# A change to a kernel

A Trainium2 kernel in raw Bass. Each change is traced through the code before it is run; then its result is given, and at the end why.

## The inputs

From the reference program:

~~~python
D_MODEL = 1024
BATCH = 1
SEQ = 512
DEPTH = 4
N_MIXERS = 3
N_A = (DEPTH + 2) // 3
N_B = (DEPTH + 1) // 3
N_C = DEPTH // 3
RMS_EPS = 1e-6
LN_EPS = 1e-5
ROPE_THETA = 10000.0
D_FF = -(-8 * D_MODEL // (3 * 256)) * 256
GM_CHUNK = 128
GM_WIDTH = 2 * D_MODEL
GM_GROUPS = 8
NSA_HEADS = 16
NSA_KV_GROUPS = 4
NSA_HPG = NSA_HEADS // NSA_KV_GROUPS
NSA_HEAD_DIM = D_MODEL // NSA_HEADS
NSA_KV = NSA_KV_GROUPS * NSA_HEAD_DIM
CMP_LEN = 32
CMP_STRIDE = 16
CMP_HIDDEN = 4 * NSA_HEAD_DIM
SEL_LEN = 64
N_SELECT = 8
WIN = 512
NSA_Q_BLOCK = 64
NSA_IN = NSA_HEADS * NSA_HEAD_DIM + 6 * NSA_KV + 3 * NSA_HEADS
RET_HEADS = 4
RET_QK_DIM = D_MODEL // RET_HEADS
RET_V_DIM = 2 * RET_QK_DIM
RET_CHUNK = 128
RET_IN = 2 * RET_HEADS * RET_QK_DIM + 2 * RET_HEADS * RET_V_DIM
kernel_name = "hybrid_gmlp_nsa_retention_trunk"
_drawn_inputs = setup_inputs
def setup_inputs(seed: int = 0) -> dict:
    key = jax.random.key(seed)
    ks = jax.random.split(key, 24)
    f32 = jnp.float32
    def dense(k, shape, fan_in):
        return jax.random.normal(k, shape, f32) * (fan_in ** -0.5)
    def gain(k, shape):
        return 1.0 + 0.05 * jax.random.normal(k, shape, f32)
    x = jax.random.normal(ks[0], (BATCH, SEQ, D_MODEL), f32)
    offs = jax.random.randint(ks[1], (BATCH, 1), 0, 4096, dtype=jnp.int32)
    positions = (offs + jnp.arange(SEQ, dtype=jnp.int32)[None, :]).astype(jnp.int32)
    return {
        "x": x,
        "positions": positions,
        "norm_g": gain(ks[2], (DEPTH, 4, D_MODEL)),
        "ffn_w_gate": dense(ks[3], (DEPTH, D_MODEL, D_FF), D_MODEL),
        "ffn_w_up": dense(ks[4], (DEPTH, D_MODEL, D_FF), D_MODEL),
        "ffn_w_down": dense(ks[5], (DEPTH, D_FF, D_MODEL), D_FF),
        "gm_w_in": dense(ks[6], (N_A, D_MODEL, 2 * GM_WIDTH), D_MODEL),
        "gm_ln_g": gain(ks[7], (N_A, GM_WIDTH)),
        "gm_ln_b": 0.02 * jax.random.normal(ks[8], (N_A, GM_WIDTH), f32),
        "gm_w_s": dense(ks[9], (N_A, GM_GROUPS, GM_CHUNK, GM_CHUNK), GM_CHUNK),
        "gm_b_s": 1.0 + 0.1 * jax.random.normal(ks[10], (N_A, GM_GROUPS, GM_CHUNK), f32),
        "gm_w_out": dense(ks[11], (N_A, GM_WIDTH, D_MODEL), GM_WIDTH),
        "nsa_w_in": dense(ks[12], (N_B, D_MODEL, NSA_IN), D_MODEL),
        "nsa_cmp_pe": 0.1 * jax.random.normal(ks[13], (N_B, 2, CMP_LEN, NSA_HEAD_DIM), f32),
        "nsa_cmp_w1": dense(ks[14], (N_B, 2, CMP_LEN * NSA_HEAD_DIM, CMP_HIDDEN), CMP_LEN * NSA_HEAD_DIM),
        "nsa_cmp_w2": dense(ks[15], (N_B, 2, CMP_HIDDEN, NSA_HEAD_DIM), CMP_HIDDEN),
        "nsa_w_out": dense(ks[16], (N_B, NSA_HEADS * NSA_HEAD_DIM, D_MODEL), NSA_HEADS * NSA_HEAD_DIM),
        "ret_w_in": dense(ks[17], (N_C, D_MODEL, RET_IN), D_MODEL),
        "ret_gn_g": gain(ks[18], (N_C, RET_HEADS * RET_V_DIM)),
        "ret_w_out": dense(ks[19], (N_C, RET_HEADS * RET_V_DIM, D_MODEL), RET_HEADS * RET_V_DIM),
    }
def setup_inputs(seed=0):
    import zlib
    import numpy as np
    out = dict(_drawn_inputs(seed))
    spreads = {}
    factors = {'gm_ln_b': 4.012}
    for name, (base, spread) in spreads.items():
        noise = np.random.default_rng([zlib.crc32(name.encode()), seed]).standard_normal(out[name].shape)
        drawn = base * np.exp(spread * noise) if base else spread * noise
        out[name] = __import__('jax').numpy.asarray(drawn.astype(out[name].dtype))
    for name, factor in factors.items():
        out[name] = (out[name] * factor).astype(out[name].dtype)
    return out
~~~

## The kernel

This version passes the check below. Parts that the changes do not touch are left out, as marked.

~~~python
from contextlib import ExitStack
import numpy as np
import concourse.bass as bass
from concourse import mybir
P = 128
SEQ = 512
D_MODEL = 1024
DT = D_MODEL // P
CH = SEQ // P
D_FF = 2816
FT = D_FF // P
KMAX = 8
# ... lines 13 to 18 left out
ROPE_THETA = 10000.0
# ... lines 20 to 28 left out
HD = 64
# ... lines 30 to 36 left out
R_QK = 256
R_V = 512
# ... lines 39 to 54 left out
NSA_UNITS = ([(m * P, "q") for m in range(8)] + [(1024 + m * P, "kc") for m in range(2)] + [(1280 + m * P, "vc") for m in range(2)]
# ... lines 56 to 62 left out
def nth(u, kinds):
    return sum(kind in kinds for _, kind in NSA_UNITS[:u])
ROPED = ("q", "ks", "kw")
VALUES = ("vs", "vw", "gate")
# ... lines 67 to 89 left out
        kind = layer % 3
        L = {"layer": layer, "kind": kind, "z": z[kind]}
# ... lines 92 to 109 left out
def build(nc, x, positions, norm_g, ffn_w_gate, ffn_w_up, ffn_w_down,
# ... lines 111 to 115 left out
    with ctx:
        at = [(nc.sbuf_base + 63) // 64 * 64]
        def place(name, shape, dt=f32, offset=None):
            size = int(np.prod(shape[1:])) * 4
            if offset is None:
                offset = at[0]
                at[0] += size
            return nc.alloc_sbuf_tensor_at(name, shape, dt, offset=offset)
        h = place("h", [P, DT, SEQ])
        a_hi = place("a_hi", [P, DT, SEQ], f32r)
        off_lo = at[0]
# ... lines 127 to 131 left out
        B = at[0]
        at[0] += 2 * FT * SEQ * 4
        work = place("work", [P, 6, SEQ])
        off_sq = at[0]
# ... lines 136 to 140 left out
        gain = place("gain", [P, 16, DT])
        lnp = place("lnp", [P, 112])
        r4 = place("r4", [P, 8])
        rows = place("rows", [P, P])
# ... lines 145 to 151 stand in the diff
        hid_hi = place("hid_hi", [P, FT, SEQ], f32r, B)
        hid_lo = place("hid_lo", [P, FT, SEQ], f32r, B + 44 * KB)
        x_tok = place("x_tok", [P, CH, D_MODEL], f32, B)
        y_tok = place("y_tok", [P, CH, D_MODEL], f32, B)
# ... lines 156 to 183 left out
        t_sin = place("t_sin", [P, SEQ], f32, off_a + 12 * KB)
# ... lines 185 to 193 left out
        n_sin = place("n_sin", [P, SEQ], f32, B + 60 * KB)
# ... lines 195 to 202 left out
        perm = place("perm", [P, P], f32, B + 71 * KB)
# ... lines 204 to 219 left out
        tr = psum("tr", 2)
# ... lines 221 to 224 left out
        names = """id_in params cols_done gain_ready ones_ready x_in_a x_in_b x_tr h_init
            half_done f_sq7 f_left f_all h_part stat_r
            hi_done lo_done unit_done acc_free f_sq ss_sum stat_f stat_h stat_rd root_done r_ready
            r4_ready r_spread f_scaled h_new a_hi_done h_sq a_lo_done
            silu_done hid_mul hid_hi_done hid_lo_done
            v_mm gelu_done v_stat v_agg var_rd var_root rstd_ready
            ws_in bs_in ws_masked ws_tr ws_t_done ws_sum_mm ws_sum_done
            vn_done mix_done bt_done xb_done pm_done g_hi_done g_lo_done
            freq_in pos_in tab_moved tab_in trig_step trig_ready sin_done rope_out rv_tr rv_done rs_done ro_done
            o_sum r_mean_mm r_mu_ready ro_cen ro_sq ro_csum r_var_mm r_var_rd r_root r_sd_ready ry_done rg_done y_hi_done y_lo_done
            n_tab_in w1k_in w1v_in n_zero rot_done rope_t n_rope kd_dup kc_done nv_tr nv_done sig_done gt_done mask_r
            stg_ready cmp_mm h1_done kcmp_mm kcmp_x kcmp_rot kcmp_done vcmp_mm vblk_done
            sc_even sc_mm sm_done pexp pc_done pc_tr pc_t pvc_mm ocmp_done dve_step
            s_mm max_done exp_done t_mm pt_done pv_mm rs_inv o_rd o_add ot_tr o_hi_done o_lo_done
            y_tr y_sb stored""".split()
        s = {n: sem(n) for n in names}
        (id_in, params, cols_done, gain_ready, ones_ready, x_in_a, x_in_b, x_tr, h_init,
         half_done, f_sq7, f_left, f_all, h_part, stat_r,
         hi_done, lo_done, unit_done, acc_free, f_sq, ss_sum, stat_f, stat_h, stat_rd, root_done, r_ready,
         r4_ready, r_spread, f_scaled, h_new, a_hi_done, h_sq, a_lo_done,
         silu_done, hid_mul, hid_hi_done, hid_lo_done,
         v_mm, gelu_done, v_stat, v_agg, var_rd, var_root, rstd_ready,
         ws_in, bs_in, ws_masked, ws_tr, ws_t_done, ws_sum_mm, ws_sum_done,
         vn_done, mix_done, bt_done, xb_done, pm_done, g_hi_done, g_lo_done,
         freq_in, pos_in, tab_moved, tab_in, trig_step, trig_ready, sin_done, rope_out, rv_tr, rv_done, rs_done, ro_done,
         o_sum, r_mean_mm, r_mu_ready, ro_cen, ro_sq, ro_csum, r_var_mm, r_var_rd, r_root, r_sd_ready, ry_done, rg_done, y_hi_done, y_lo_done,
         n_tab_in, w1k_in, w1v_in, n_zero, rot_done, rope_t, n_rope, kd_dup, kc_done, nv_tr, nv_done, sig_done, gt_done, mask_r,
         stg_ready, cmp_mm, h1_done, kcmp_mm, kcmp_x, kcmp_rot, kcmp_done, vcmp_mm, vblk_done,
         sc_even, sc_mm, sm_done, pexp, pc_done, pc_tr, pc_t, pvc_mm, ocmp_done, dve_step,
         s_mm, max_done, exp_done, t_mm, pt_done, pv_mm, rs_inv, o_rd, o_add, ot_tr, o_hi_done, o_lo_done,
         y_tr, y_sb, stored) = [s[n] for n in names]
        def tile(ap, k):
            return ap[k] if isinstance(ap, list) else ap[:, k, :]
        def wide(w, slot):
# ... lines 259 to 274 left out
        def squares_of(t):
            return sq[:, t // 2, half(t % 2)] if t < 4 else work[:, t // 2 - 2, half(t % 2)]
        def side_of(hd):
            return slice(HD * (hd % 2), HD * (hd % 2) + HD)
# ... lines 279 to 282 left out
        def _(sp):
# ... lines 284 to 299 left out
            for L in PL:
# ... lines 301 to 318 left out
                if L["kind"] == 1:
                    for u, (c0, _) in enumerate(NSA_UNITS):
                        load(L["n_in"] + u, (L["n_in"] + u) % SLOTS, nsa_w_in[z, :, c0:c0 + P], DT)
                        if u == ENTRY + 1:
                            sp.wait_ge(a_lo_done, 2 * DT * (L["b_in"] + 1))
                            sp.dma_start(perm[:, :], c_perm).then_inc(n_tab_in, 16)
                            sp.dma_start(causal[:, :], c_causal).then_inc(n_tab_in, 16)
                            sp.dma_start(cmp_bias[:, :, :], c_cmp_bias).then_inc(n_tab_in, 16)
                            sp.dma_start(cmp_keep[:, :, :], c_cmp_keep).then_inc(n_tab_in, 16)
                            for br in range(2):
                                for side in range(2 - br):
                                    sp.dma_start(w2[:, br, :, side * HD:(side + 1) * HD],
                                                 nsa_cmp_w2[z, br].rearrange("(k p) n -> p k n", p=P)).then_inc(n_tab_in, 16)
                    stream(L["n_out"], 2, 4, lambda i, j: cols(nsa_w_out[z], 0, D_MODEL, i * (4 * P) + j * P), ONE)
                if L["kind"] == 2:
                    def ret_in(i, j):
                        base, width = [(0, R_QK), (1024, R_QK), (2048, R_V), (4096, R_V)][[0, 0, 1, 1, 2, 2, 2, 2, 3, 3, 3, 3][j]]
# ... lines 336 to 348 left out
        def _(pe):
# ... lines 350 to 353 left out
            def entry(b):
                n0, o0 = stage_start(b)
                units = [((n0 + j) % SLOTS, (o0 + j) % BANKS) for j in range(ENTRY)]
                wait(pe, acc_free, o0 + ENTRY - BANKS)
# ... lines 358 to 380 left out
                wait(pe, acc_free, o0 + ENTRY - BANKS + 1)
# ... lines 382 to 390 left out
            def value_entry(L):
# ... lines 392 to 395 left out
                wait(pe, acc_free, o0 - 1)
# ... lines 397 to 457 left out
            def tail(b, kts, rhs_hi, rhs_lo):
# ... lines 459 to 461 left out
                for hf in range(2):
                    dst = acc[:, (o0 - 1) % BANKS, half(0)] if hf == 0 else tr[:, 0, half(1)]
                    for kk, (t, k) in enumerate(steps):
                        slot = (n7 + t) % SLOTS
                        if hf == 0 and k == 0:
                            pe.wait_ge(lo_done, n7 + t + 1)
                            if t == 0:
                                wait(pe, acc_free, o0 - BANKS)
# ... lines 470 to 491 left out
            def piece(n0, o0, G, j, k, rhs_hi, rhs_lo):
                slot, bank, kk = (n0 + j) % SLOTS, (o0 + j // G) % BANKS, (j % G) * KMAX + k
                if k == 0:
                    pe.wait_ge(lo_done, n0 + j + 1)
                    if j % G == 0:
                        wait(pe, acc_free, o0 + j // G - BANKS + 1)
# ... lines 498 to 501 left out
            def dense(n0, o0, iters, U, kts, rhs_hi, rhs_lo, peel_first=0, after=None, entry_of=None, begun=0, operand=None, tail_of=None):
# ... lines 503 to 506 left out
                def step(i):
                    for j in range(U):
# ... lines 509 to 520 left out
                        if t == 0:
                            wait(pe, acc_free, i * oU + (o0 + j // G - BANKS + 1))
# ... lines 523 to 533 left out
            def gmlp(L):
# ... lines 535 to 537 left out
                for grp in range(1, VAL_GROUPS):
# ... lines 539 to 551 left out
                    if grp == 1:
                        pe.wait_ge(ws_masked, z + 1)
                        for g in range(GM_GROUPS):
                            last = pe.transpose(tr[:, g // 4, (g % 4) * P:(g % 4 + 1) * P], ws_raw[:, g, :], ident[:, :])
# ... lines 556 to 562 left out
                def mix(m):
# ... lines 564 to 566 left out
                    for c in range(CH):
                        last = pe.matmul(tr[:, m % 2, c * P:(c + 1) * P], gvt[:, c, m * P:(m + 1) * P], ws_t[:, m // 2, :], start=True, stop=True)
                    last.then_inc(mix_done, 1)
                for j in range(M):
# ... lines 571 to 574 left out
                    else:
                        pe.wait_ge(acc_free, o0 + j - BANKS + 1)
# ... lines 577 to 586 left out
                        mix(M - 2)
                    if m == 5:
                        mix(M - 1)
            def attention(L):
                n0, o0 = L["n_in"], L["o_in"]
# ... lines 592 to 599 stand in the diff
                for u in range(len(NSA_UNITS) + 1):
                    if u < len(NSA_UNITS):
                        slot, bank = (n0 + u) % SLOTS, (o0 + u) % BANKS
                        if u == 0:
                            entry(L["b_in"])
                        elif u > ENTRY:
                            pe.wait_ge(lo_done, n0 + u + 1)
                            wait(pe, acc_free, o0 + u - BANKS + 1)
                            for k in range(DT):
                                last = product(acc[:, bank, :], w_hi[:, slot, k, :], w_lo[:, slot, k, :],
                                               a_hi[:, k, :], a_lo[:, k, :], k == 0, k == DT - 1)
                            last.then_inc(unit_done, 1)
                    v = u - 1
                    if v < 0:
# ... lines 614 to 624 stand in the diff
                        bank_read(v - 2)
                        for c in range(CH):
                            last = pe.transpose(tr[:, v % 2, c * P:(c + 1) * P], work[:, v % 2, c * P:(c + 1) * P], ident[:, :])
                        last.then_inc(nv_tr, 1)
                pe.wait_ge(acc_free, o0 + len(NSA_UNITS))
                for br in range(2):
                    pe.wait_ge(w1v_in if br else w1k_in, 16)
# ... lines 632 to 638 left out
                pe.wait_ge(rope_t, 12)
                pe.wait_ge(nv_done, 5)
                for hh in range(2):
                    last = pe.matmul(tr[:, 0, 0:G_NSA * N_CMP].rearrange("p (g n) -> p g n", g=G_NSA), w2[:, 0, hh, :], h1k[:, hh, :, 0:N_CMP], start=hh == 0, stop=hh == 1)
                last.then_inc(kcmp_mm, 1)
                pe.wait_ge(h1_done, 4)
                pe.wait_ge(n_zero, 4)
                for g in range(G_NSA):
                    for hh in range(2):
                        last = pe.matmul(st[:, 0, g * HD:(g + 1) * HD],
                                         h1v[:, hh, g, :], w2[:, 1, hh, 0:HD],
# ... lines 650 to 652 left out
                pe.matmul(tr[:, 1, 0:G_NSA * N_CMP], perm[:, :], work[:, 0, 0:G_NSA * N_CMP], start=True, stop=True).then_inc(kcmp_rot, 1)
                pe.wait_ge(kcmp_done, 1)
                pe.wait_ge(n_rope, 12)
                pe.wait_ge(kd_dup, 4)
                for c in range(CH + 1):
# ... lines 658 to 667 left out
                    if v >= 0:
                        pe.wait_ge(pc_done, v + 1)
                        wait(pe, pc_t, v - 1)
                        for g in range(G_NSA):
                            last = pe.transpose(tr[:, v % 2, g * P:(g + 1) * P], ex[:, v % 2, g * P:(g + 1) * P], ident[:, :])
# ... lines 673 to 680 left out
                pe.wait_ge(mask_r, 2)
                pe.wait_ge(pc_done, CH)
                for s in range(len(STEPS) + 2):
# ... lines 684 to 711 left out
                    if v >= 0:
# ... lines 713 to 718 left out
                        for c, banks, cols in PARTS[kind]:
                            for x in range(2):
                                to = (2 * c + x) * HD
# ... lines 722 to 741 left out
            def retention(L):
# ... lines 743 to 750 left out
                def head(i):
                    later = not (isinstance(i, int) and i == 0)
                    for j in range(12):
# ... lines 754 to 759 left out
                        wait(pe, acc_free, i * 20 + (o0 + j - BANKS + 1))
# ... lines 761 to 764 left out
                        if 5 <= j <= 8:
                            e = j - 5
                            pe.wait_ge(acc_free, i * 20 + (o0 + 4 + e + 1))
# ... lines 768 to 828 left out
        def _(act):
# ... lines 830 to 845 left out
            def residual(b):
# ... lines 847 to 853 left out
                for t in range(DT - 1):
# ... lines 855 to 859 left out
                    if L and t == 2:
                        for k, table in enumerate((t_sin, t_cos)):
                            act.wait_ge(trig_ready, L["trig"] + k + 1)
# ... lines 863 to 867 left out
            def boundary(b):
                n0, o0 = stage_start(b)
                G = last_tile_units(b)
                def last_squares(hf):
# ... lines 872 to 876 left out
                    act.activation(work[:, 3, half(hf)], src, ACT.Square).then_inc(f_sq7, 1)
# ... lines 878 to 918 left out
                act.activation(work[:, 2, :], st[:, 0, :], ACT.Copy).then_inc(h_part, 1)
# ... lines 920 to 926 left out
            def duplicate(v):
# ... lines 928 to 930 left out
                act.wait_ge(n_rope, i + 1)
# ... lines 932 to 934 left out
                last.then_inc(kd_dup, 1)
            act.dma_start(freq[:, :], c_freq).then_inc(freq_in, 16)
# ... lines 937 to 941 left out
            for L in PL:
                z, b = L["z"], L["b_in"]
                if L["kind"] == 0:
# ... lines 945 to 959 left out
                    for grp in range(1, VAL_GROUPS):
                        for kq in range(4):
                            split_unit(n0 + 4 * grp + kq + AHEAD)
                            if grp == 2 and kq == 0:
                                act.wait_ge(ws_tr, z + 1)
                                act.activation(ws_t[:, :, :].rearrange("p (a g) t -> p a (g t)", a=2), tr[:, :, :], ACT.Copy).then_inc(ws_t_done, 1)
# ... lines 966 to 973 left out
                    for j in range(M):
# ... lines 975 to 978 left out
                        act.wait_ge(acc_free, o0 + j + 1)
# ... lines 980 to 985 left out
                if L["kind"] == 1:
                    n0, o0 = L["n_in"], L["o_in"]
                    for u in range(len(NSA_UNITS) + 1):
                        if u == 10:
                            act.wait_ge(n_tab_in, 16 * 7)
                            act.activation(causal_r[:, :, :], causal[:, :].unsqueeze(1).broadcast_to([P, 2, P]), ACT.Copy).then_inc(mask_r, 1)
                            act.activation(ident_r[:, :], ident[:, :], ACT.Copy).then_inc(mask_r, 1)
# ... lines 993 to 998 stand in the diff
                            for side in range(2):
                                for l2 in range(2):
                                    last = act.activation(kc2[l2 * HD:(l2 + 1) * HD, t // 2, 2 * (t % 2) + side, 0:SEQ - l2],
                                                          work[side * HD:(side + 1) * HD, u % 2, l2:SEQ], ACT.Copy)
                            last.then_inc(kc_done, 1)
                        if kind == "gate":
                            act.wait_ge(acc_free, o0 + u + 1)
                            act.activation(work[:, u % 2, :], work[:, u % 2, :], ACT.Sigmoid).then_inc(sig_done, 1)
                        v = u - 1
                        kind = NSA_UNITS[v][1] if v >= 0 else ""
                        if kind in VALUES:
                            i = nth(v, VALUES)
                            act.wait_ge(nv_tr, i + 1)
                            src = tr[:, v % 2, :].rearrange("p (c t) -> p c t", c=CH)
                            dst = gt[:, :, :] if kind == "gate" else vt[:, i // 2, :, (i % 2) * P:(i % 2 + 1) * P]
                            act.activation(dst, src, ACT.Copy).then_inc(nv_done, 1)
                        v = u - 2
                        if v >= 0 and NSA_UNITS[v][1] in ("ks", "kw"):
                            duplicate(v)
                    act.wait_ge(unit_done, n0 + len(NSA_UNITS))
                    for br in range(2):
                        act.dma_start(w1[:, br, :, :], nsa_cmp_w1[z, br].rearrange("(j p) n -> p j n", p=P)).then_inc(w1v_in if br else w1k_in, 16)
                    act.wait_ge(n_zero, 4)
# ... lines 1022 to 1032 left out
                    for r in range(4):
                        act.activation(vblk[32 * r:32 * r + 32, :, HD * r:HD * (r + 1)],
                                       st[32 * r:32 * r + 32, 0, 0:G_NSA * HD].rearrange("p (g d) -> p g d", g=G_NSA), ACT.Copy).then_inc(vblk_done, 1)
                    for c in range(CH):
# ... lines 1037 to 1041 left out
                        act.activation(pt[:, c % 2, :], tr[:, c % 2, :], ACT.Copy).then_inc(pc_t, 1)
# ... lines 1043 to 1053 left out
                    for t in range(DT):
                        act.wait_ge(ot_tr, t + 1)
                        act.activation(o_hi[:, t, :], tr[:, t % 2, :], ACT.Copy).then_inc(o_hi_done, 1)
                if L["kind"] == 2:
                    act.dma_start(decay[:, :, :], c_decay).then_inc(tab_in, 16)
                    def head(i):
                        later = not (isinstance(i, int) and i == 0)
                        for j in range(12):
# ... lines 1062 to 1073 left out
                            if j >= 8:
                                act.wait_ge(acc_free, i * 20 + (L["o_in"] + j + 1))
# ... lines 1076 to 1099 left out
                def swiglu(i):
                    for j in range(4):
# ... lines 1102 to 1104 left out
                        if j % 2 == 0:
                            act.wait_ge(acc_free, i * 4 + (L["o_up"] + j + 1))
                            act.activation(work[:, 2 * p, :], work[:, 2 * p, :], ACT.Silu).then_inc(silu_done, 1)
                        else:
                            act.wait_ge(hid_mul, q + 1)
                            act.activation(hid_hi[:, i * 2 + p, :], work[:, 2 * p, :], ACT.Copy).then_inc(hid_hi_done, 1)
# ... lines 1111 to 1113 left out
            for k in range(2 * CH):
                act.wait_ge(y_tr, k + 1)
                act.activation(y_tok[:, k // 2, (k % 2) * SEQ:(k % 2 + 1) * SEQ], tr[:, k % 2, :], ACT.Copy).then_inc(y_sb, 1)
        @block.vector
        def _(dve):
# ... lines 1119 to 1127 left out
            def leave(n, dst, bank, scale=None):
                dve.wait_ge(unit_done, n + 1)
                if scale is None:
                    dve.tensor_copy(dst, acc[:, bank, :]).then_inc(acc_free, 1)
                else:
                    dve.tensor_tensor(dst, acc[:, bank, :], scale, ALU.mult).then_inc(acc_free, 1)
            def split_unit(n):
                split_lo(n, n % SLOTS)
            def residual(b):
# ... lines 1137 to 1139 left out
                for t in range(DT - 1):
# ... lines 1141 to 1143 left out
                    dve.tensor_copy(F[:, t, :], acc[:, (o0 + t) % BANKS, :]).then_inc(acc_free, 1)
                    if t == 1 and rotary_after(b):
                        trig(rotary_after(b))
            def boundary(b):
# ... lines 1148 to 1150 left out
                def last_tile(hf):
                    dve.wait_ge(f_sq7, 2 * (b - 1) + hf + 1)
                    src = acc[:, bank, half(0)] if hf == 0 else tr[:, 0, half(1)]
                    dve.tensor_copy(F[:, DT - 1, half(hf)], src).then_inc(acc_free if hf == 0 else f_left, 1)
                    dve.wait_ge(ss_sum, DT * b)
                    dve.tensor_tensor(SS[:, half(hf)], SS[:, half(hf)], work[:, 3, half(hf)], ALU.add).then_inc(f_all, 1)
                def mean(hf):
                    dve.wait_ge(stat_f, 2 * (b - 1) + hf + 1)
                    dve.tensor_scalar(r4[:, 2 * hf:2 * hf + 2], tr[:, 1, 2 * hf:2 * hf + 2], 1.0 / D_MODEL, RMS_EPS,
                                      ALU.mult, ALU.add).then_inc(stat_rd, 1)
# ... lines 1161 to 1165 left out
                def scale(hf, t):
# ... lines 1167 to 1169 left out
                    if t == DT - 1:
                        dve.wait_ge(acc_free if hf == 0 else f_left, o0 if hf == 0 else b)
                    rows = st[:, 1, half(0)] if hf == 0 else acc[:, bank, half(1)]
                    dve.scalar_tensor_tensor(tmp(t), F[:, t, half(hf)], gain[:, g, t:t + 1], rows, ALU.mult, ALU.mult).then_inc(f_scaled, 1)
# ... lines 1174 to 1176 left out
                def first(hf, t):
                    k = step_of(0, hf, t)
                    dve.wait_ge(x_tr, k)
                    dve.tensor_copy(h[:, t, half(hf)], tr[:, (k - 1) % 2, half(hf)]).then_inc(h_init, 1)
                if b:
                    split_unit(n0 + AHEAD - G)
                    dve.wait_ge(acc_free, o0 - 1)
# ... lines 1184 to 1212 left out
                dve.tensor_scalar(r4[:, 0:CH], tr[:, 1, CH:2 * CH], 1.0 / (32 * D_MODEL), RMS_EPS, ALU.mult, ALU.add).then_inc(stat_rd, 1)
# ... lines 1214 to 1219 left out
            def low(b, hf, t):
                g = 4 * PL[b // 2]["layer"] + 2 * (b % 2)
                dve.wait_ge(a_hi_done, step_of(b, hf, t))
                dve.scalar_tensor_tensor(a_lo[:, t, half(hf)], h[:, t, half(hf)], gain[:, g, t:t + 1], a_hi[:, t, half(hf)].bitcast(f32),
                                         ALU.mult, ALU.subtract).then_inc(a_lo_done, 1)
            trig_count = [0]
            def trig(L):
# ... lines 1227 to 1230 left out
                ang, turns, col = t_ang[:, :], t_turns[:, :], L["kind"] - 1
# ... lines 1232 to 1234 left out
                link(dve.tensor_scalar(ang, turns, freq[:, col:col + 1], None, ALU.mult))
                link(dve.tensor_scalar(turns, ang, 1.0 / (2 * np.pi), ROUNDER, ALU.mult, ALU.add))
                link(dve.tensor_scalar(turns, turns, ROUNDER, None, ALU.subtract))
                for part in TWO_PI:
                    link(dve.scalar_tensor_tensor(ang, turns, -part, ang, ALU.mult, ALU.add))
# ... lines 1240 to 1246 stand in the diff
                step_count = [0]
                def link(ins):
                    step_count[0] += 1
                    ins.then_inc(dve_step, 1)
                    dve.wait_ge(dve_step, step_count[0])
                dve.wait_ge(tab_moved, 32 * (L["tab"] + 1))
                for u in range(len(NSA_UNITS) + 1):
                    if u < len(NSA_UNITS):
                        kind = NSA_UNITS[u][1]
                        if u >= 2:
                            ahead(n0, 0, 1, u)
                            was = NSA_UNITS[u - 2][1]
                            if was in ROPED:
                                dve.wait_ge(rope_t, nth(u - 2, ROPED) + 1)
                            elif was in VALUES:
                                dve.wait_ge(nv_tr, nth(u - 2, VALUES) + 1)
                            else:
                                dve.wait_ge(kc_done, nth(u - 2, ("kc", "vc")) + 1)
                        dve.wait_ge(unit_done, n0 + u + 1)
                        dst, src = work[:, u % 2, :], acc[:, (o0 + u) % BANKS, :]
                        if kind == "q":
                            dve.scalar_tensor_tensor(dst, src, NSA_SCALE, R[:, :], ALU.mult, ALU.mult).then_inc(acc_free, 1)
                        else:
                            dve.tensor_tensor(dst, src, R[:, :], ALU.mult).then_inc(acc_free, 1)
# ... lines 1271 to 1284 stand in the diff
                    for j in range(16):
                        k = 16 * br + j
                        wait(dve, cmp_mm, k - 1)
                        dve.tensor_scalar(stg[:, j % 2, :, 0:N_CMP], kc2[:, br, :, 2 * j:2 * j + CMP_STRIDE * (N_CMP - 1) + 1:CMP_STRIDE],
                                          lnp[:, 80 + 16 * br + j:81 + 16 * br + j], None, ALU.add).then_inc(stg_ready, 1)
                kx, kt = work[:, 0, 0:G_NSA * N_CMP], work[:, 1, 0:G_NSA * N_CMP]
                kr = work[:, 2, 0:G_NSA * N_CMP]
# ... lines 1292 to 1297 left out
                dve.wait_ge(nv_tr, 5)
                dve.wait_ge(n_rope, 12)
                dve.tensor_copy(kx, tr[:, 0, 0:G_NSA * N_CMP]).then_inc(kcmp_x, 1)
                dve.wait_ge(kcmp_x, 1)
                dve.tensor_tensor(by_group(kt), by_group(kx), over_groups(n_cos), ALU.mult)
                dve.wait_ge(kcmp_rot, 1)
                link(dve.tensor_tensor(by_group(kr), by_group(tr[:, 1, 0:G_NSA * N_CMP]), over_groups(n_sin), ALU.mult))
# ... lines 1305 to 1309 left out
                def compressed_out(c):
                    dve.wait_ge(pvc_mm, c + 1)
                    dve.tensor_tensor(otok[:, c, :].rearrange("p (h d) -> p h d", d=HD), acc[:, 2:4, :].rearrange("p a (h d) -> p (a h) d", d=HD),
                                      csm[:, c, :].unsqueeze(2).broadcast_to([P, H_NSA, HD]), ALU.mult).then_inc(ocmp_done, 1)
                dve.wait_ge(n_zero, 4)
                dve.wait_ge(nv_done, 5)
                for c in range(CH):
# ... lines 1317 to 1325 left out
                    link(dve.tensor_tensor(rows32, rows32, cmp_keep[:, c, 0:N_CMP].unsqueeze(1).broadcast_to(over), ALU.mult))
# ... lines 1327 to 1329 left out
                    dve.tensor_tensor(csm[:, c, :], csm[:, c, :], gate(c, 0), ALU.mult).then_inc(pc_done, 1)
# ... lines 1331 to 1335 left out
                for s in range(n + 2):
# ... lines 1337 to 1349 left out
                    if 0 <= v < n:
# ... lines 1351 to 1353 left out
                        dve.tensor_copy(pt[:, 2 * (v % 2):2 * (v % 2) + 2, 0:cols], tr[:, :, 0:cols]).then_inc(pt_done, 1)
                    v = s - 2
                    if v >= 0 and STEPS[v][2] == len(PARTS) - 1:
# ... lines 1357 to 1361 left out
                        dve.tensor_tensor(scl[:, g % 2, :].rearrange("p (c x) -> p c x", x=2), scl[:, g % 2, :].rearrange("p (c x) -> p c x", x=2),
                                          gates, ALU.mult).then_inc(rs_inv, 1)
# ... lines 1364 to 1366 left out
                        dve.tensor_tensor(work[:, g % 2, :].rearrange("p (e d) -> p e d", d=HD), acc[:, 2 + g % 2, :].rearrange("p (e d) -> p e d", d=HD),
                                          scl[:, g % 2, :].unsqueeze(2).broadcast_to([P, 2 * CH, HD]), ALU.mult).then_inc(o_rd, 1)
                for t in range(DT):
                    dve.wait_ge(o_hi_done, t + 1)
                    dve.tensor_tensor(o_lo[:, t, :], tr[:, t % 2, :], o_hi[:, t, :].bitcast(f32), ALU.subtract).then_inc(o_lo_done, 1)
            dve.memset(ones[:, :], 1.0).then_inc(ones_ready, 1)
            dve.wait_ge(cols_done, 1)
            dve.tensor_copy(gain[:, :, :], tr[:, 0, 0:P]).then_inc(gain_ready, 1)
            dve.wait_ge(cols_done, 2)
            dve.tensor_copy(lnp[:, :], tr[:, 1, 0:112]).then_inc(gain_ready, 1)
# ... lines 1377 to 1380 left out
            for L in PL:
                z, b = L["z"], L["b_in"]
                if L["kind"] == 0:
# ... lines 1384 to 1401 left out
                    def gate_in(m):
                        dve.scalar_tensor_tensor(work[:, m % 2, 0:P], ws_sum[:, m // 2, :], lnp[:, 32 + M * z + m:33 + M * z + m],
                                                 bs[:, m // 2, :], ALU.mult, ALU.add).then_inc(bt_done, 1)
# ... lines 1405 to 1407 left out
                        dve.scalar_tensor_tensor(work[:, 2 + m % 3, :].rearrange("p (c t) -> p c t", c=CH),
                                                 tr[:, m % 2, :].rearrange("p (c t) -> p c t", c=CH), lnp[:, M * z + m:M * z + m + 1],
                                                 work[:, m % 2, 0:P].unsqueeze(1).broadcast_to([P, CH, P]),
                                                 ALU.mult, ALU.add).then_inc(xb_done, 1)
                    for j in range(M):
                        split_unit(n0 + 16 + j + AHEAD)
                        if j == 0:
# ... lines 1415 to 1418 left out
                            for c in range(2):
                                dve.tensor_scalar(gvt[:, c, :], gvt[:, c, :], vmv[:, c, 0:1], vsd[:, c:c + 1], ALU.subtract, ALU.mult).then_inc(vn_done, 1)
                        leave(n0 + 16 + j, gu[:, j, :], (o0 + j) % BANKS, R[:, :])
                        if j == 0:
                            for c in range(2, CH):
                                dve.tensor_scalar(gvt[:, c, :], gvt[:, c, :], vmv[:, c, 0:1], vsd[:, c:c + 1], ALU.subtract, ALU.mult).then_inc(vn_done, 1)
# ... lines 1425 to 1439 left out
                if L["kind"] == 2:
# ... lines 1441 to 1475 left out
                    def head(i):
                        later = not (isinstance(i, int) and i == 0)
                        for j in range(12):
# ... lines 1479 to 1484 left out
                            elif 4 <= j < 8:
# ... lines 1486 to 1488 left out
                                dve.tensor_tensor(work[:, 4 + e % 2, :], acc[:, (o0 + j) % BANKS, :], R[:, :], ALU.mult).then_inc(acc_free, 1)
# ... lines 1490 to 1501 left out
                        for m in range(CH):
                            dve.wait_ge(rs_done, i * 4 + (m + 1))
                            dve.scalar_tensor_tensor(rp[m][:, :], acc[:, (o0 + m) % BANKS, 0:SEQ - m * P], R_QK ** -0.5,
                                                     decay[:, i, 0:SEQ - m * P], ALU.mult, ALU.mult).then_inc(acc_free, 1)
                        for e in range(4):
                            dve.wait_ge(ro_done, i * 4 + (e + 1))
                            dve.tensor_copy(ro[:, e, :], acc[:, (o0 + e) % BANKS, :]).then_inc(acc_free, 1)
# ... lines 1509 to 1532 left out
        def _(pool):
# ... lines 1534 to 1543 left out
            for L in PL:
                z, b = L["z"], L["b_in"]
                if L["kind"] == 0:
# ... lines 1547 to 1550 left out
                    for m in range(M):
                        pool.wait_ge(gelu_done, 2 * M * z + M + m + 1)
                        pool.wait_ge(xb_done, M * z + m + 1)
                        pool.tensor_tensor(gu[:, m, :], work[:, 2 + m % 3, :], gu[:, m, :], ALU.mult).then_inc(pm_done, 1)
                if L["kind"] == 1:
                    pool.wait_ge(a_lo_done, 2 * DT * (b + 1))
                    pool.memset(h1v[:, :, :, :], 0.0).then_inc(n_zero, 1)
                    pool.memset(vblk[:, :, :], 0.0).then_inc(n_zero, 1)
                    pool.memset(ex[:, 0, :], 0.0).then_inc(n_zero, 1)
                    pool.memset(ex[:, 1, :], 0.0).then_inc(n_zero, 1)
                    for u, (_, kind) in enumerate(NSA_UNITS):
                        if kind not in ROPED:
                            continue
                        pool.wait_ge(rope_t, nth(u, ROPED) + 1)
                        t1, t2 = work[:, 2 + u % 2, :], work[:, 4 + u % 2, :]
                        if kind == "q":
                            pool.tensor_tensor(nq[:, u, :], t1, t2, ALU.add).then_inc(n_rope, 1)
                        else:
                            pool.tensor_tensor(t1, t1, t2, ALU.add).then_inc(n_rope, 1)
                    for g in range(H_NSA):
# ... lines 1571 to 1575 left out
                        pool.tensor_tensor(otok[:, :, at_hp], otok[:, :, at_hp], work[:, g % 2, :].rearrange("p (c d) -> p c d", c=CH), ALU.add).then_inc(o_add, 1)
                if L["kind"] == 2:
                    o0 = L["o_in"]
                    def head(i):
                        later = not (isinstance(i, int) and i == 0)
                        for k in range(2):
                            dst = rq if k == 0 else rk
                            pool.wait_ge(acc_free, i * 20 + (o0 + 2 * k + 2))
                            if later:
                                pool.wait_ge(rs_done, i * 4)
                            pool.tensor_tensor(dst[:, 0, :], work[:, 0, :], work[:, 2, :], ALU.subtract)
                            pool.tensor_tensor(dst[:, 1, :], work[:, 3, :], work[:, 1, :], ALU.add).then_inc(rope_out, 1)
# ... lines 1588 to 1590 left out
                    def output_sum(i):
                        if not (isinstance(i, int) and i == 0):
                            pool.wait_ge(r_var_rd, i)
                        for e in range(1, 4):
                            pool.wait_ge(acc_free, i * 20 + (o0 + 16 + e + 1))
# ... lines 1596 to 1609 left out
                def swiglu(i):
                    for p in range(2):
                        q = i * 2 + (L["q_up"] + p)
                        pool.wait_ge(silu_done, q + 1)
                        pool.wait_ge(acc_free, i * 4 + (L["o_up"] + 2 * p + 2))
                        pool.tensor_tensor(work[:, 2 * p, :], work[:, 2 * p, :], work[:, 2 * p + 1, :], ALU.mult).then_inc(hid_mul, 1)
                        pool.wait_ge(hid_hi_done, q + 1)
                        pool.tensor_tensor(hid_lo[:, i * 2 + p, :], work[:, 2 * p, :], hid_hi[:, i * 2 + p, :].bitcast(f32),
                                           ALU.subtract).then_inc(hid_lo_done, 1)
                loop(pool, 11, swiglu)
# ... lines 1620 to 1633 stand in the diff
    seen = (ends[None, None, :] <= (p[:, None, None] + P * np.arange(CH)[None, :, None])) & (np.arange(32) < N_CMP)
    nsa = {"c_perm": perm, "c_causal": causal, "c_cmp_bias": np.where(seen, 0.0, MASKED), "c_cmp_keep": np.where(seen, 1.0, 0.0)}
    return {"c_identity": np.eye(P, dtype=np.float32), "c_freq": freq.astype(np.float32), "c_decay": decay.astype(np.float32),
            **{name: a.astype(np.float32) for name, a in nsa.items()}}
_INS = ["x", "positions", "norm_g", "ffn_w_gate", "ffn_w_up", "ffn_w_down", "gm_w_in", "gm_ln_g", "gm_ln_b",
        "gm_w_s", "gm_b_s", "gm_w_out", "nsa_w_in", "nsa_cmp_pe", "nsa_cmp_w1", "nsa_cmp_w2", "nsa_w_out",
        "ret_w_in", "ret_gn_g", "ret_w_out"]
def kernel(**inputs):
# ... lines 1642 to 1644 left out
    arrays = {name: np.ascontiguousarray(inputs[name]) for name in _INS}
# ... lines 1646 to 1651 left out
~~~

## The check

Each version is built for the chip and then run in the instruction-level simulator with its race detector on. The run must end, and the outputs must be finite and agree with the reference within bounds. A version can fail by a data race, a semaphore race, a deadlock, NaN or inf, wrong values, a read of memory that it has not written, or a refusal by the build. The simulator fills memory that was never written with NaN and refuses most reads of bytes that still belong to an earlier tile.

## Change 1, to the kernel above

~~~diff
--- before.py
+++ after.py
@@ -145,7 +145,7 @@
         vstat = place("vstat", [P, CH, VAL_GROUPS, 6])
         vmv = place("vmv", [P, CH, 2])
         vsd = place("vsd", [P, CH])
-        freq = place("freq", [P, 2], f32, at[0] + 16)
+        freq = place("freq", [P, 3], f32, at[0] + 16)
         at[0] += 32
         assert at[0] <= nc.sbuf_usable_end, (at[0], nc.sbuf_usable_end)
         KB = 1024
@@ -592,8 +592,6 @@
                 def bank_read(u):
                     while u >= 0:
                         kind = NSA_UNITS[u][1]
-                        if kind in ROPED:
-                            return pe.wait_ge(rope_t, nth(u, ROPED) + 1)
                         if kind in VALUES:
                             return pe.wait_ge(nv_done, nth(u, VALUES) + 1)
                         u -= 2
@@ -614,11 +612,7 @@
                         pe.wait_ge(n_tab_in, 16 * 7)
                         continue
                     kind = NSA_UNITS[v][1]
-                    if kind in ROPED:
-                        pe.wait_ge(acc_free, o0 + v + 1)
-                        bank_read(v - 2)
-                        pe.matmul(tr[:, v % 2, :], perm[:, :], work[:, v % 2, :], start=True, stop=True).then_inc(rot_done, 1)
-                    elif kind in VALUES:
+                    if kind in VALUES:
                         pe.wait_ge(acc_free, o0 + v + 1)
                         if kind == "gate":
                             pe.wait_ge(sig_done, 1)
@@ -993,6 +987,14 @@
                         kind = NSA_UNITS[u][1] if u < len(NSA_UNITS) else ""
                         if kind and u >= 2:
                             ahead(n0, 0, 1, u)
+                        if kind in ROPED:
+                            earlier = [w for w in range(u) if NSA_UNITS[w][1] in ROPED and w % 2 == u % 2]
+                            act.wait_ge(acc_free, o0 + u + 1)
+                            if earlier:
+                                act.wait_ge(n_rope, nth(earlier[-1], ROPED) + 1)
+                            for quarter in range(4):
+                                to, of = 32 * quarter, 32 * (quarter ^ 1)
+                                act.dma_start(work[to:to + 32, 4 + u % 2, :], work[of:of + 32, u % 2, :]).then_inc(rot_done, 16)
                         if kind in ("kc", "vc"):
                             t = nth(u, ("kc", "vc"))
                             act.wait_ge(acc_free, o0 + u + 1)
@@ -1240,7 +1242,10 @@
                 link(dve.tensor_scalar(ang, ang, PI, -PI, ALU.min, ALU.max))
                 link(dve.tensor_scalar(turns, ang, -1.0, None, ALU.mult))
                 link(dve.tensor_tensor(turns, turns, ang, ALU.min))
-                dve.tensor_copy(t_sin[:, :], ang).then_inc(trig_ready, 1)
+                if L["kind"] == 1:
+                    dve.tensor_scalar(t_sin[:, :], ang, freq[:, 2:3], None, ALU.mult).then_inc(trig_ready, 1)
+                else:
+                    dve.tensor_copy(t_sin[:, :], ang).then_inc(trig_ready, 1)
                 dve.tensor_scalar(t_cos[:, :], turns, float(np.float32(np.pi / 2)), None, ALU.add).then_inc(trig_ready, 1)
             def attention(L):
                 n0, o0 = L["n_in"], L["o_in"]
@@ -1271,14 +1276,14 @@
                     v = u - 1
                     if v >= 0 and NSA_UNITS[v][1] in ROPED:
                         i = nth(v, ROPED)
-                        dve.wait_ge(rot_done, i + 1)
+                        dve.wait_ge(rot_done, 64 * (i + 1))
                         before = [w for w in range(v) if NSA_UNITS[w][1] in ROPED and w % 2 == v % 2]
                         if before:
                             dve.wait_ge(n_rope, nth(before[-1], ROPED) + 1)
                             if NSA_UNITS[before[-1]][1] != "q":
                                 dve.wait_ge(kd_dup, nth(before[-1], ("ks", "kw")) + 1)
                         dve.tensor_tensor(work[:, 2 + v % 2, :], work[:, v % 2, :], n_cos[:, :], ALU.mult)
-                        dve.tensor_tensor(work[:, 4 + v % 2, :], tr[:, v % 2, :], n_sin[:, :], ALU.mult).then_inc(rope_t, 1)
+                        dve.tensor_tensor(work[:, 4 + v % 2, :], work[:, 4 + v % 2, :], n_sin[:, :], ALU.mult).then_inc(rope_t, 1)
                 dve.wait_ge(kc_done, 4)
                 dve.wait_ge(n_tab_in, 16 * 7)
                 for br in range(2):
@@ -1620,14 +1625,14 @@
                 residual_sum(L["b_end"])
 def constants():
     p = np.arange(P)
-    freq = np.stack([ROPE_THETA ** -((p % 32) / 32.0), ROPE_THETA ** -(p / 128.0)], 1)
+    freq = np.stack([ROPE_THETA ** -((p % 32) / 32.0), ROPE_THETA ** -(p / 128.0), np.where(p % HD < HD // 2, -1.0, 1.0)], 1)
     log_gamma = np.log1p(-(2.0 ** (-5.0 - np.arange(RH))))
     rel = np.arange(SEQ)[None, :] - p[:, None]
     decay = np.where(rel[:, None, :] >= 0, np.exp(log_gamma[None, :, None] * np.maximum(rel, 0)[:, None, :]), 0.0)
     perm = np.zeros((P, P))
     for base in (0, HD):
         for d in range(HD // 2):
-            perm[base + d + HD // 2, base + d] = -1.0
+            perm[base + d + HD // 2, base + d] = 1.0
             perm[base + d, base + d + HD // 2] = 1.0
     causal = np.where(p[None, :] <= p[:, None], 0.0, MASKED)
     ends = CMP_STRIDE * np.arange(32) + CMP_LEN - 1
~~~

### Trace

1. Hunks in order.
- `freq` goes from [P, 2] to [P, 3] at `at[0] + 16`.
- PE `bank_read` loses its ROPED wait on `rope_t`.
- PE loses the perm matmul into `tr[:, v % 2, :]` and its `rot_done` increment of 1.
- ACT gains four `dma_start` per roped unit, from `work[:, u % 2]` to `work[:, 4 + u % 2]`, each adding 16 to `rot_done`.
- DVE writes `t_sin` scaled by `freq[:, 2:3]` for kind 1.
- DVE waits `rot_done` at `64 * (i + 1)` and multiplies `work[:, 4 + v % 2, :]` in place by `n_sin`.
- `constants()` gives `freq` a sign column, and `perm` loses its minus signs.

2. Space for `freq`. Three fp32 are 12 bytes. Starting 16 bytes in, they end at byte 28, and `at[0] += 32` covers that. The declaration of `c_freq` in DRAM is in left-out lines, so its width is not shown.

3. Does the sign survive? The old matmul gave out[base+d] = -x[base+d+32] and out[base+d+32] = x[base+d]. The new copies swap 32-row quarters: quarter 0 reads 32..63, quarter 1 reads 0..31, quarter 2 reads 96..127, quarter 3 reads 64..95. The sign column is -1 where `p % HD < 32`. `t_sin` still holds an angle at that point, clamped to [-PI, PI]; the later sine is odd, so negating the angle negates the sine on just those rows. `t_cos` is built from `turns`, which is unaffected. The values agree.

4. Compressed keys still use `perm` in `kcmp_rot`, and DVE multiplies that result by `over_groups(n_sin)`. With an all-positive `perm` and a signed `n_sin`, the product is again the old one. The other kind, 2, keeps `tensor_copy` for `t_sin`.

5. PE side after the removals. Counting the kinds from the waits that remain, there are 12 roped units, 4 of kc/vc and 5 value units, 21 in all. Before this change a roped unit wrote `tr`, and `bank_read` protected that bank until DVE had read it. Now roped units neither write nor read `tr`. A transpose for a value unit needs only the previous value unit of the same parity, which `return pe.wait_ge(nv_done, nth(u, VALUES) + 1)` gives. Before `kcmp_mm`, `pe.wait_ge(nv_done, 5)` covers both banks. The wait for `n_tab_in` stays, and `perm` is read only afterwards.

6. Is the new ACT source ready? For unit u, `act.wait_ge(acc_free, o0 + u + 1)` is met by the DVE instruction that fills `work[:, u % 2, :]`. The increment sits on that instruction, so the data is complete. All operands are SBUF, fp32 to fp32, so the HWDGE queue is a legal route with no cast. Each copy has partitions in dim 0 only.

7. Is the destination free? `work[:, 4 + u % 2]` was last read by the pool add of the previous roped unit of that parity. For u=2, `earlier[-1]` is 0, so ACT waits for `n_rope` 1. For u=12, `earlier[-1]` is 6, so it waits for 7. Both cover that reader. `duplicate` reads `t1` in slots 2 and 3 and does not touch 4 and 5.

8. Can this deadlock? ACT at u=2 needs `n_rope` 1, hence `rope_t` 1, hence DVE at its trip u=1 passing `rot_done` 64, which needs the four DMAs issued by ACT at u=0. Those were already issued. The chain points backward at every trip, with the last roped units the same. No cycle.

9. Which increments can meet `dve.wait_ge(rot_done, 64 * (i + 1))`? Take the first trips.
- DVE trip 0 fills `work[:, 0]`, making `acc_free` o0+1. ACT u=0 issues four DMAs, D0a..D0d, and waits for none of them.
- DVE trip 1 fills `work[:, 1]`, making `acc_free` o0+2, and only then reaches v=0 with its wait for `rot_done` 64.
- ACT at u=1 waits for `acc_free` o0+2 and has an empty `earlier`, so it issues D1a..D1d at once on the same semaphore.
Nothing requires `rot_done` to be 64 before D1 goes out.

10. Can D1's increments fill the count for D0? The Trainium skill's DMA page says completion is not FIFO per issuing engine, and that two DMAs in flight on one semaphore let the later one's engine completions fill the earlier one's count. Here engines that are already done with D1a can fill the count to 64 while another engine is still writing its part of D0d, partitions 96..127. HWDGE makes this easier: a 32-partition copy can use 16 engines, and each engine adds its own 1 independently. Sharing one queue does not close this.

11. A middle trip. At u=4, `earlier[-1]` is 2, so ACT waits for `n_rope` 3. That implies DVE has passed 64*3 for unit 2, but unit 3's DMAs (i=3, wait value 256) need not have landed. At that point units 3 and 4 are both in flight, and DVE's wait for 256 can be met by unit 4's increments. At u=7, units 6 and 7 overlap in the same way. The parity wait allows a depth of two, while one semaphore whose waits count only the earlier group supports only one outstanding group. The last pair of roped units overlaps likewise; its final wait, 64*12 = 768, counts everything and is sound.

12. What follows from a wait met early? DVE reads and rewrites `work[:, 4 + v % 2, :]` while D0d still writes it, and after `rope_t` DVE may overwrite `work[:, v % 2]` while D0d still reads it. So the data ordering also rests on that ambiguous count. The root is the semaphore: the wait has several possible sets of increments.

13. Does anything else on ACT separate the groups? `ahead(n0, 0, 1, u)` runs from u=2 and concerns weight splitting; its body is not shown, but at u=1 it is not called. For u=1 the `acc_free` wait is the only printed wait that runs between the two groups; the branches for kc and gate do not apply to a "q" unit.

14. Weighing. Values, signs, space and PSUM use hold on the printed lines. The fault is `rot_done` shared by two DMA groups in flight, first met at DVE v=0 against ACT u=1. It exists in the dependency structure itself, so a race detector should report it whatever the simulated timing. The likeliest report is a semaphore race on `rot_done`; a data race on `work[:, 4]` is the second candidate, since it is the consequence of that wait. The forecast is failure by a semaphore race.

Verdict before the run: it fails with a semaphore race (chance of passing: 10 in 100).

### Result

The version failed with a semaphore race.

~~~text
SemaphoreRace: DVE (I-15624) waits for semaphore $192 rot_done >= 64, which can be met by Activation (I-12867) (incremented it to 16), Activation (I-12868) (incremented it to 32), Activation (I-12869) (incremented it to 48), Activation (I-12870) (incremented it to 64) and also by Activation (I-12872) (incremented it to 80), Activation (I-12873) (incremented it to 96), Activation (I-12874) (incremented it to 112), Activation (I-12875) (incremented it to 128): on hardware the wait may pass after either.
~~~

## Trying a fix

Steps 9 and 10 found this: the DVE wait for 64 is the one at v=0. I-12867 to I-12870 are the ACT copies of u=0, and I-12872 to I-12875 those of u=1. Each group must be issued only after the previous group has fully landed.

~~~diff
--- before.py
+++ after.py
@@ -993,4 +993,6 @@
                             if earlier:
                                 act.wait_ge(n_rope, nth(earlier[-1], ROPED) + 1)
+                            if u:
+                                act.wait_ge(rot_done, 64 * nth(u, ROPED))
                             for quarter in range(4):
                                 to, of = 32 * quarter, 32 * (quarter ^ 1)
~~~

Before roped unit i, ACT waits for 64 * i, the exact total of the earlier groups. Every uncounted increment is then ordered after the counted ones, at all 12 waits. The copies wait for nothing once issued, so no cycle arises. No space or semaphore is added. The remaining risk is a second fault that the first hid, likely in left-out uses of work slots 4 and 5 or in the sine tables. Chance of passing: 86 in 100.

The patched version passed the check.

The pass confirms that the added ACT wait removes the reported race in the simulator; no chip ran it. The patch cures the fault, yet orders more than the data need: it gives up the overlap of two groups that the slots by parity allowed. "Each group must be issued only after the previous group has fully landed" is false as a must: one semaphore per parity would do too. The forecast's doubts about slots 4 and 5 guessed at left-out lines.

## Why change 1 failed

The Trainium skill's page on DMA bandwidth and descriptors gives the rule: completion is not FIFO per issuing engine, and a later DMA's early completions can fill an earlier one's count. An uncounted increment is safe once it is ordered after the wait, or after the increments that the wait counted; here the second group was ordered after neither.

Before the change, `rot_done` counted one PE matmul per unit, and matmuls complete in program order. A chip could be harmed: DVE could multiply `work[:, 4, :]` by `n_sin` while a 32-partition quarter is still stale.

The trace in hindsight. Steps 9 and 10 decided it: two groups could be in flight on one count.

Step 3's odd sine and step 7's remark on `duplicate` rested on left-out bodies. Step 11's "The last pair of roped units overlaps likewise" and step 7's case of u=12 rested on the left-out end of `NSA_UNITS`.

The data race named in steps 12 and 14 is a consequence of the early wait, not a second fault, and the ACT wait on the earlier total removes it. The patched version keeps the sign column, the copies and the parity wait, so its pass bears out, in the simulator, what steps 2, 3, 7 and 8 say of space, values, the free destination and deadlock.

To carry over. When a matmul is replaced by DMAs that count on one semaphore, check whether the next group can be issued before the previous full count has been waited for. A buffer wait by parity permits two groups in flight, so where a wait counts only the earlier group, either give each parity its own semaphore, or order the issue of the next group after the previous total has been reached or after the wait for it; a wait on that total in the issuing engine is one way.
